# How the squares for the three grouped norms in the projection rounds are formed and split into high and low parts on the Scalar and Vector engines

A Trainium2 kernel in raw Bass, reviewed for correctness before it was run.

## The reference

~~~python
import math
import jax, jax.numpy as jnp
from jax import lax
import numpy as np
D_MODEL = 1024
BATCH = 1
SEQ = 1024
DEPTH = 1
D_MIX = D_MODEL
A_GROUPS = 8
A_GROUP_DIM = 64
A_WIDTH = A_GROUPS * A_GROUP_DIM
A_CONV = 3
DN_HEADS = 4
DN_HEAD_DIM = 128
DN_WIDTH = DN_HEADS * DN_HEAD_DIM
DN_CONV = 4
CHUNK = 64
D_FF = 2816
FF_CONV = 3
P_IN = 3 * A_WIDTH + 4 * DN_WIDTH + 2 * DN_HEADS
N_MOD = 6
EPS = 1e-6
kernel_name = "hybrid_shortconv_gdn_convffn_adaln"
def rmsnorm(x, w):
    xf = x.astype(jnp.float32)
    y = xf * lax.rsqrt(jnp.mean(xf * xf, axis=-1, keepdims=True) + EPS)
    return (y * w.astype(jnp.float32)).astype(x.dtype)
def l2norm(x):
    xf = x.astype(jnp.float32)
    return xf * lax.rsqrt(jnp.sum(xf * xf, axis=-1, keepdims=True) + EPS)
def causal_dwconv(x, w):
    width, ch = w.shape
    return lax.conv_general_dilated(
        x, w[:, None, :].astype(x.dtype), window_strides=(1,), padding=[(width - 1, 0)],
        dimension_numbers=('NWC', 'WIO', 'NWC'), feature_group_count=ch)
def to_chunks(t):
    b, l, h = t.shape[:3]
    t = t.reshape(b, l // CHUNK, CHUNK, h, *t.shape[3:])
    return jnp.moveaxis(t, 3, 1)
def gated_delta_rule(q, k, v, g, beta):
    b, l, h, dk = q.shape
    dv = v.shape[-1]
    q, k, v, g, beta = (to_chunks(t) for t in (q * dk ** -0.5, k, v, g, beta))
    g = jnp.cumsum(g, axis=-1)
    pos = jnp.arange(CHUNK)
    causal = pos[:, None] >= pos[None, :]
    strict = pos[:, None] > pos[None, :]
    gdiff = jnp.where(causal, g[..., :, None] - g[..., None, :], 0.0)
    decay = jnp.where(causal, jnp.exp(gdiff), 0.0)
    k_beta = k * beta[..., None]
    lower = jnp.where(strict, jnp.einsum('bhncd,bhnsd->bhncs', k_beta, k) * decay, 0.0)
    rhs = jnp.concatenate([v * beta[..., None], k_beta * jnp.exp(g)[..., None]], axis=-1)
    sol = lax.linalg.triangular_solve(lower, rhs, left_side=True, lower=True, unit_diagonal=True)
    u, w = sol[..., :dv], sol[..., dv:]
    intra = jnp.where(causal, jnp.einsum('bhncd,bhnsd->bhncs', q, k) * decay, 0.0)
    q_dec = q * jnp.exp(g)[..., None]
    k_dec = k * jnp.exp(g[..., -1:] - g)[..., None]
    chunk_decay = jnp.exp(g[..., -1])
    def step(state, inp):
        u_i, w_i, q_i, k_i, a_i, cd_i = inp
        v_new = u_i - jnp.einsum('bhcd,bhde->bhce', w_i, state)
        o_i = jnp.einsum('bhcd,bhde->bhce', q_i, state) + jnp.einsum('bhcs,bhse->bhce', a_i, v_new)
        state = state * cd_i[..., None, None] + jnp.einsum('bhcd,bhce->bhde', k_i, v_new)
        return state, o_i
    xs = tuple(jnp.moveaxis(t, 2, 0) for t in (u, w, q_dec, k_dec, intra, chunk_decay))
    state0 = jnp.zeros((b, h, dk, dv), jnp.float32)
    _, o = lax.scan(step, state0, xs)
    return jnp.transpose(o, (1, 0, 3, 2, 4)).reshape(b, l, h, dv)
def setup_inputs(seed: int = 0) -> dict:
    key = jax.random.key(seed)
    ks = jax.random.split(key, 20)
    f32 = jnp.float32
    def nrm(k, shape, s):
        return jax.random.normal(k, shape, f32) * s
    def gain(k, shape):
        return 1.0 + 0.02 * jax.random.normal(k, shape, f32)
    dt = jnp.exp(jax.random.uniform(ks[10], (DEPTH, DN_HEADS), f32, math.log(1e-3), math.log(1e-1)))
    return {
        'x': nrm(ks[0], (BATCH, SEQ, D_MODEL), 1.0),
        'c': nrm(ks[1], (BATCH, D_MODEL), 1.0),
        'ada_w': nrm(ks[2], (DEPTH, D_MODEL, N_MOD * D_MODEL), 0.5 * D_MODEL ** -0.5),
        'ada_b': nrm(ks[3], (DEPTH, N_MOD * D_MODEL), 0.02),
        'norm1_w': gain(ks[4], (DEPTH, D_MODEL)),
        'w_in': nrm(ks[5], (DEPTH, D_MODEL, P_IN), D_MODEL ** -0.5),
        'conv_a_w': nrm(ks[6], (DEPTH, A_CONV, A_WIDTH), A_CONV ** -0.5),
        'norm_a_w': gain(ks[7], (DEPTH, A_WIDTH)),
        'conv_qkv_w': nrm(ks[8], (DEPTH, DN_CONV, 3 * DN_WIDTH), DN_CONV ** -0.5),
        'a_log': jnp.log(jax.random.uniform(ks[9], (DEPTH, DN_HEADS), f32, 1.0, 16.0)),
        'dt_bias': dt + jnp.log(-jnp.expm1(-dt)),
        'norm_dn_w': gain(ks[11], (DEPTH, DN_HEAD_DIM)),
        'w_out': nrm(ks[12], (DEPTH, D_MIX, D_MODEL), D_MIX ** -0.5),
        'norm2_w': gain(ks[13], (DEPTH, D_MODEL)),
        'w_up': nrm(ks[14], (DEPTH, D_MODEL, 2 * D_FF), D_MODEL ** -0.5),
        'conv_ff_w': nrm(ks[15], (DEPTH, FF_CONV, 2 * D_FF), FF_CONV ** -0.5),
        'w_down': nrm(ks[16], (DEPTH, D_FF, D_MODEL), D_FF ** -0.5),
        'norm_f_w': gain(ks[17], (D_MODEL,)),
    }
def reference(x, c, ada_w, ada_b, norm1_w, w_in, conv_a_w, norm_a_w, conv_qkv_w, a_log,
              dt_bias, norm_dn_w, w_out, norm2_w, w_up, conv_ff_w, w_down, norm_f_w):
    b, l, _ = x.shape
    cut = np.cumsum([A_WIDTH, A_WIDTH, A_WIDTH, 3 * DN_WIDTH, DN_WIDTH, DN_HEADS]).tolist()
    c_act = jax.nn.silu(c)
    for i in range(DEPTH):
        mod = (c_act @ ada_w[i] + ada_b[i])[:, None, :]
        sh1, sc1, gt1, sh2, sc2, gt2 = jnp.split(mod, N_MOD, axis=-1)
        h = rmsnorm(x, norm1_w[i]) * (1.0 + sc1) + sh1
        p = h @ w_in[i]
        a_b, a_c, a_x, qkv, z, beta_logit, alpha = jnp.split(p, cut, axis=-1)
        ya = a_b * causal_dwconv(a_c * a_x, conv_a_w[i])
        ya = rmsnorm(ya.reshape(b, l, A_GROUPS, A_GROUP_DIM),
                     norm_a_w[i].reshape(A_GROUPS, A_GROUP_DIM)).reshape(b, l, A_WIDTH)
        qkv = jax.nn.silu(causal_dwconv(qkv, conv_qkv_w[i]))
        q, k, v = jnp.split(qkv.reshape(b, l, 3 * DN_HEADS, DN_HEAD_DIM), 3, axis=2)
        beta = jax.nn.sigmoid(beta_logit.astype(jnp.float32))
        g = -jnp.exp(a_log[i].astype(jnp.float32)) * jax.nn.softplus(
            alpha.astype(jnp.float32) + dt_bias[i].astype(jnp.float32))
        o = gated_delta_rule(l2norm(q), l2norm(k), v.astype(jnp.float32), g, beta).astype(x.dtype)
        o = rmsnorm(o, norm_dn_w[i]) * jax.nn.silu(z.reshape(b, l, DN_HEADS, DN_HEAD_DIM))
        yb = o.reshape(b, l, DN_WIDTH)
        y = jnp.concatenate([ya, yb], axis=-1) @ w_out[i]
        x = x + gt1 * y
        h = rmsnorm(x, norm2_w[i]) * (1.0 + sc2) + sh2
        gate, up = jnp.split(causal_dwconv(h @ w_up[i], conv_ff_w[i]), 2, axis=-1)
        x = x + gt2 * ((jax.nn.silu(gate) * up) @ w_down[i])
    return rmsnorm(x, norm_f_w)
_drawn_inputs = setup_inputs
def setup_inputs(seed=0):
    import zlib
    import numpy as np
    out = dict(_drawn_inputs(seed))
    spreads = {}
    factors = {'norm1_w': 6.676,
     'norm_a_w': 8.0,
     'a_log': 3.026,
     'norm_dn_w': 8.0,
     'norm2_w': 8.0,
     'norm_f_w': 2.887}
    for name, (base, spread) in spreads.items():
        noise = np.random.default_rng([zlib.crc32(name.encode()), seed]).standard_normal(out[name].shape)
        drawn = base * np.exp(spread * noise) if base else spread * noise
        out[name] = __import__('jax').numpy.asarray(drawn.astype(out[name].dtype))
    for name, factor in factors.items():
        out[name] = (out[name] * factor).astype(out[name].dtype)
    return out
~~~

## The kernel before

This version passed the check below.

Parts that the change does not touch are left out, as marked.

~~~python
import math
from contextlib import ExitStack
import concourse.bass as bass
from concourse import mybir
F32 = mybir.dt.float32
F32R = mybir.dt.float32r
ALU = mybir.AluOpType
ACT = mybir.ActivationFunctionType
AX_X = mybir.AxisListType.X
P = 128
KIB = 1024
BANK = 512
def ds(start, n):
    return bass.ds(start, n)
def build_program(nc, x, c, ada_w, ada_b, norm1_w, w_in, conv_a_w, norm_a_w, conv_qkv_w, a_log,
                  dt_bias, norm_dn_w, w_out, norm2_w, w_up, conv_ff_w, w_down, norm_f_w, out):
    L, D = x.shape[1], x.shape[2]
    DFF = w_down.shape[1]
    AW = conv_a_w.shape[2]
    DNW = conv_qkv_w.shape[2] // 3
    NH = a_log.shape[1]
    KT = D // P
    TT = L // P
    AT = AW // P
    FT = DFF // P
    NMOD = ada_b.shape[1] // D
    EPS = 1e-6
    GROUP = 64
    LEVELS = 7
    assert (L, D, AT, NH, DNW) == (1024, 1024, 4, 4, NH * P) and FT % 2 == 0
    ctx = ExitStack()
    with ctx:
# ... lines 33 to 40 left out
        h = sb("h", o_h, [TT, 2, KT, P], F32R)
        q_t = sb("q_t", o_q, [NH, L])
        k_t = sb("k_t", o_k, [NH, L])
        v_t = sb("v_t", o_v, [NH, L])
        z_t = sb("z_t", o_z, [NH, L])
        a_t = sb("a_t", o_a, [AT, L])
        cursor = [o_c]
        def small(name, shape, dt=F32):
# ... lines 49 to 60 left out
        NA_ROWS = KT * 3 + NMOD * KT + AT + 1 + 3 * AT
        NB_ROWS = 4 * 3 * NH + 2 * FT
        NC_ROWS = 2 * 2 * FT
# ... lines 64 to 97 left out
        WSLOTS = 3
        w_split = sb("w_split", o_w, [WSLOTS, 2, KT, P], F32R)
        w_raw = sb("w_raw", o_w + 24 * KIB, [WSLOTS, KT, P])
        cx = sb("cx", o_w + 36 * KIB, [L])
        sq = sb("sq", o_w + 40 * KIB, [L])
        sq_hi = sb("sq_hi", o_w + 36 * KIB, [L], F32R)
        sq_lo = sb("sq_lo", o_w + 40 * KIB, [L], F32R)
        ada_raw = sb("ada_raw", o_w + 44 * KIB, [2, KT, P])
        ada_sum = small("ada_sum", [6, P])
        def dn(name, n, slots=None):
            shape = [NH, P] if slots is None else [slots, NH, P]
            return sb(name, o_w + 2 * n * KIB, shape)
        kc = dn("kc", 0)
# ... lines 111 to 149 left out
        ps = ctx.enter_context(nc.psum_tensor("ps", [P, 8, BANK], F32))
        def bank(n, count=1, width=None):
            v = ps[:, n:n + count, :].rearrange("p b n -> p (b n)")
            return v if width is None else v.rearrange("p (q n) -> p q n", n=width)
        def sem(name):
            return ctx.enter_context(nc.semaphore(name))
        def sems(name, count):
            return [sem(f"{name}{n}") for n in range(count)]
        class s:
# ... lines 159 to 195 left out
            dn_r = sem("dn_r")
            dn_egb = sem("dn_egb")
            dn_kg = sem("dn_kg")
            dn_o = sem("dn_o")
            dn_qd = sem("dn_qd")
            ya_hi = sem("ya_hi")
            ya_lo = sem("ya_lo")
            wo_hi = sem("wo_hi")
            yb_hi = sem("yb_hi")
            yb_lo = sem("yb_lo")
            stat_mm = sem("stat_mm")
            gates_ready = sem("gates_ready")
            masks_ready = sem("masks_ready")
            gate_row_ready = sem("gate_row_ready")
            wo_gated = sem("wo_gated")
            wg_hi = sem("wg_hi")
            wu_hi = sem("wu_hi")
            wd_gated = sem("wd_gated")
            wd_hi = sem("wd_hi")
            act_hi = sem("act_hi")
            act_lo = sem("act_lo")
            act_past_wait = sem("act_past_wait")
            norm_inv = sem("norm_inv")
            norm_rstd = sem("norm_rstd")
            norm_ss = sem("norm_ss")
            norm_hf = sem("norm_hf")
            gates_in = sem("gates_in")
            gate_act = sem("gate_act")
            stat_ln = sem("stat_ln")
            stat_rs = sem("stat_rs")
            sq_raw = sem("sq_raw")
            sq_hi_done = sem("sq_hi_done")
            ax_taken = sem("ax_taken")
            cx_ready = sem("cx_ready")
            conv_tapped = sem("conv_tapped")
            ya_raw = sem("ya_raw")
            k_norm = sem("k_norm")
            conv_step = sem("conv_step")
            silu_done = sem("silu_done")
            ya_norm = sem("ya_norm")
            q_norm = sem("q_norm")
            z_taken = sems("z_taken", 2)
            dn_p_b = sem("dn_p_b")
            dn_gb = sem("dn_gb")
            dn_kt = sem("dn_kt")
            dn_cum = sem("dn_cum")
            dn_a = sem("dn_a")
            dn_rr = sem("dn_rr")
            dn_dec = sem("dn_dec")
            dn_kdec = sem("dn_kdec")
            dn_o_copied = sem("dn_o_copied")
            dn_t1 = sem("dn_t1")
            dn_t1_copied = sem("dn_t1_copied")
            dn_b = sem("dn_b")
            dn_v = sem("dn_v")
            dn_um_copied = sem("dn_um_copied")
            gate_mm = sem("gate_mm")
            dn_al = sem("dn_al")
            yb_rs_used = sem("yb_rs_used")
            osq_ready = sem("osq_ready")
            ostat_mm = sem("ostat_mm")
            ostat_ln = sem("ostat_ln")
            ostat_rs = sem("ostat_rs")
            yb_ready = sem("yb_ready")
            out_a_mm = sem("out_a_mm")
            x2_out = sem("x2_out")
            norm_turned = sem("norm_turned")
            gate_tile_mm = sem("gate_tile_mm")
            ff_tapped = sem("ff_tapped")
            cg_conv = sem("cg_conv")
            cg_silu = sem("cg_silu")
            down_tile_mm = sem("down_tile_mm")
            up_tile_mm = sem("up_tile_mm")
            act_ready = sem("act_ready")
            x2_mlp = sem("x2_mlp")
            rows_turned = sem("rows_turned")
            norm_ms = sem("norm_ms")
            norm_xn = sem("norm_xn")
            ada_acc = sem("ada_acc")
            ada_first_mm = sem("ada_first_mm")
            mod_step = sem("mod_step")
            ba_rows_ready = sem("ba_rows_ready")
            ba_turned = sem("ba_turned")
            gate_step = sem("gate_step")
            sq_ready = sem("sq_ready")
            mod_taken = sem("mod_taken")
            dn_p_a = sem("dn_p_a")
            dn_t_a = sem("dn_t_a")
            dn_t_b = sem("dn_t_b")
            dn_kk = sem("dn_kk")
            dn_s = sem("dn_s")
            dn_vn = sem("dn_vn")
            dn_st = sem("dn_st")
            diag_ready = sem("diag_ready")
            out_mm = sem("out_mm")
            norm_step = sem("norm_step")
            cg_step = sem("cg_step")
            cu_step = sem("cu_step")
            cu_conv = sem("cu_conv")
        def rows(ap):
            return ap.rearrange("a (r n) -> (a r) n", n=P)
        x_pairs = x.rearrange("b (t p) d -> p (b t) d", p=P)
        out_rows = out.rearrange("b (t p) d -> (b t) p d", p=P)
        ada_v = ada_w.rearrange("o (k p) n -> p (o k) n", p=P)
        win_v = w_in.rearrange("o (k p) n -> p (o k) n", p=P)
        wup_v = w_up.rearrange("o (k p) n -> p (o k) n", p=P)
        wout_v = w_out.rearrange("o (k p) n -> p (o k) n", p=P)
        wdown_v = w_down.rearrange("o (k p) n -> p (o k) n", p=P)
        C_C, C_N1, C_N2, C_ADAB = 0, KT, 2 * KT, 3 * KT
        C_NA = C_ADAB + NMOD * KT
        C_DN = C_NA + AT
        C_CA = C_DN + 1
        C_QKV, C_FF2 = 0, 4 * 3 * NH
        SH1, SC1, GT1, SH2, SC2, GT2 = (m * KT for m in range(6))
        N1, N2, NF = 0, TT, 2 * TT
        UNITS = 2 * KT
        TH = TT // 2
        M2, LO2 = UNITS, UNITS // 2
        TURN_BANKS = 5
        BA_BANK = [7, 0]
        def x_rows(tt):
            return x_lo4[:, tt, :] if tt < TH else x_hi4[:, tt - TH, :]
        def unit(store, part, u):
            half = u // KT
            return store[:, half * TH:(half + 1) * TH, part, u % KT, :]
        def hf_unit(u):
            return hf[:, u % KT, :].rearrange("p (t n) -> p t n", n=P)
        AX, AC, AB, Q, K, V, Z = range(7)
        NPOS = 7
        W_BASE = [2 * AW, AW, 0, 3 * AW, 3 * AW + DNW, 3 * AW + 2 * DNW, 3 * AW + 3 * DNW]
        W_SLOT = [0, 1, 2, 0, 1, 2, 1]
        USES = [W_SLOT.count(n) for n in range(WSLOTS)]
        T_BANK = [0, 2, 0, 2, 0, 2, 0]
        ADA_AFTER = {AX: [0], AC: [1], AB: [2], Q: [3], K: [4, 5], V: [6, 7]}
        def ada_columns_of(b):
            return ada_sum[:, b, :] if b < 6 else ada_raw[:, b % 2, 0, :]
        def use(pos, j):
            slot = W_SLOT[pos]
# ... lines 334 to 340 left out
        def slot_free(pos, j):
# ... lines 342 to 344 left out
            last = max(p for p in range(NPOS) if W_SLOT[p] == W_SLOT[pos])
            return nth(last, j) - NPOS if pos == AX else j * NPOS
        A_LEVELS = [1]
        B_LEVELS = list(range(2, LEVELS))
        LA, LB = len(A_LEVELS), len(B_LEVELS)
        (A_DIAG, A_SUM, A_DIFF, A_MIN, A_KDIFF, A_MASK, A_LT0, A_LT, A_M0, A_UM, A_ATT, A_KD,
         A_CDEC) = range(1, 14)
        A_STEPS = A_CDEC
        B_STEPS = 3 * LB - 1
# ... lines 354 to 369 left out
        def _(sp):
            def load_x(n):
                sp.dma_start(x_lo4[:, 2 * n:2 * n + 2, :] if n < 2 else x_hi4[:, 2 * n - 4:2 * n - 2, :],
                             x_pairs[:, 2 * n:2 * n + 2, :]).then_inc(x_in(2 * n), 16)
            sp.dma_start(rows_a[0:KT, :], rows(c)).then_inc(s.rows_in, 16)
# ... lines 375 to 401 left out
            def load_w(pos, j):
                slot = W_SLOT[pos]
                columns = win_v[:, :, W_BASE[pos]:W_BASE[pos] + NH * P][:, :, ds(j * P, P)]
                if pos == AX and isinstance(j, int) and j == 0:
                    sp.wait_ge(s.cols_ready, 3)
                else:
                    wait(s.w_lo_done, slot_free(pos, j))
                sp.dma_start(w_raw[:, slot, :, :],
                             columns).then_inc(raw_in(slot), 16)
            def load_ada(b, j):
                first = GT1 * P + (j * 8 + b) * P
                if b < 2:
                    wait(s.ada_mm, j)
                else:
                    wait(s.ada_summed, j * 8 + b - 1)
                sp.dma_start(ada_raw[:, b % 2, :, :],
# ... lines 418 to 437 left out
            for tt in range(0, TT, 2):
                sp.wait_ge(*((s.dn_kc, TT) if tt < TH else (s.dn_vc, TT)))
                sp.dma_start(x2[:, tt:tt + 2, :], x_pairs[:, tt:tt + 2, :]).then_inc(x_in(tt), 16)
            sp.wait_ge(s.dn_over, 1)
# ... lines 442 to 467 left out
        def _(pool):
# ... lines 469 to 534 left out
            def dn_a(n, slot):
# ... lines 536 to 538 left out
                wait_reuse(pool, s.dn_o, n - 1)
                pool.tensor_tensor(qd[:, slot, :, :], q_t[:, :, ds(n * P, P)], egb[:, :, :],
                                   ALU.mult).then_inc(s.dn_qd, 1)
            def ya_lo(k):
                pool.wait_ge(s.ya_hi, k + 1)
                pool.tensor_tensor(h[:, :, 1, ds(k, 1), :].rearrange("p t a n -> p (a t) n"),
                                   a_t[:, ds(k, 1), :].rearrange("p a (t n) -> p (a t) n", n=P),
                                   h[:, :, 0, ds(k, 1), :].bitcast(F32).rearrange("p t a n -> p (a t) n"),
                                   ALU.subtract).then_inc(s.ya_lo, 1)
# ... lines 548 to 550 left out
            def yb_lo(hd):
                pool.wait_ge(s.yb_hi, hd + 1)
                pool.tensor_tensor(h[:, :, 1, AT + hd, :], q_t[:, hd, :].rearrange("p (t n) -> p t n", n=P),
                                   h[:, :, 0, AT + hd, :].bitcast(F32), ALU.subtract).then_inc(s.yb_lo, 1)
            pool.wait_ge(s.stat_mm, 3 * NH)
            pool.wait_ge(s.gates_ready, 1)
            built(pool.memset(level_mask[:, :, :], 0.0))
            for lev in range(LEVELS):
                b = 1 << lev
                nb = P // (2 * b)
                low = b if lev else 0
                m = level_mask[:, lev, :].rearrange("p (a h n) -> p a h n", h=2, n=b)[:, :, 0 if lev else 1, :]
                built(pool.memset(m, 1.0))
                built(pool.affine_select(out=m, in_=m, compare_op=ALU.is_ge, fill=0.0, base=-low,
# ... lines 565 to 620 left out
        def _(act):
# ... lines 622 to 625 left out
            def proj_hi(pos, j, free=None):
                slot = W_SLOT[pos]
                wait(raw_in(slot), 16 * use(pos, j))
                if free is not None:
                    wait(s.tile_mm, free)
                act.activation(w_split[:, slot, 0, :, :], w_raw[:, slot, :, :], ACT.Copy).then_inc(s.w_hi_done, 1)
            wait(s.cols_ready, 1)
            act.activation(c_act[:, :], col_a[:, C_C:C_C + KT], ACT.Silu).then_inc(s.c_act_ready, 1)
# ... lines 634 to 637 left out
            for tt in range(TT):
                wait(x_in(tt), 16)
                if tt >= 2:
                    wait(s.norm_ss, N1 + tt - 1)
                act.activation(squares[:, tt % 2, :], x_rows(tt), ACT.Square,
                               accum_out=ss[:, tt:tt + 1]).then_inc(s.norm_ss, 1)
                if tt % 2 and tt > 1:
                    root(tt // 2 - 1)
            root(TT // 2 - 1)
            proj_hi(AX, 0)
            for u in range(UNITS):
                wait(s.norm_hf, u + 1)
                act.activation(unit(h, 0, u), hf_unit(u), ACT.Copy).then_inc(s.norm_hi, 1)
            wait(s.gates_in, 1)
            act.activation(tmp_g[:, :, :], tmp_g[:, :, :], ACT.Exp).then_inc(s.gate_act, 1)
            act.activation(beta[:, :, :], ba[:, :, 0:NH], ACT.Exp, scale=-1.0).then_inc(s.gate_act, 1)
            wait(s.gate_rows_in, 32)
            act.activation(gate_rows[:, 0, :], gate_rows[:, 0, :], ACT.Exp).then_inc(s.gate_act, 1)
            wait(s.gate_act, 1)
            act.activation(tmp_g[:, :, :], tmp_g[:, :, :], ACT.Ln, bias=one_col[:, 0:1]).then_inc(s.gate_act, 1)
            def tap(dst, src, weights, col, done):
                act.activation(dst, src, ACT.Copy, scale=weights[:, ds(col, 1)]).then_inc(done, 1)
            def inverse_norm(n, scale, bias):
                wait(s.stat_mm, n + 1)
                act.activation(sq[:, :], bank(4, 2), ACT.Ln, bias=eps_col[:, 0:1], scale=scale).then_inc(s.stat_ln, 1)
                wait(s.stat_ln, n + 1)
                if bias is None:
                    act.activation(sq[:, :], sq[:, :], ACT.Exp, scale=-0.5).then_inc(s.stat_rs, 1)
                else:
                    act.activation(sq[:, :], sq[:, :], ACT.Exp, scale=-0.5, bias=bias[:, 0:1]).then_inc(s.stat_rs, 1)
            def flat(store, j):
                return store[:, ds(j, 1), :].rearrange("p a n -> p (a n)")
            def squares_of(store, j, n):
                act.activation(sq[:, :], flat(store, j), ACT.Square).then_inc(s.sq_raw, 1)
                wait(s.sq_raw, 3 * j + n + 1)
                act.activation(sq_hi[:, :], sq[:, :], ACT.Copy).then_inc(s.sq_hi_done, 1)
            def proj_round(j, last):
                proj_hi(AC, j, j * NPOS)
                wait(s.tile_mm, j * NPOS + 1)
                act.activation(flat(a_t, j), bank(T_BANK[AX], 2), ACT.Copy).then_inc(s.ax_taken, 1)
                proj_hi(AB, j)
                wait(s.cx_ready, j + 1)
                tap(flat(a_t, j), cx[:, :], col_a, C_CA + 2 * AT + j, s.conv_tapped)
                proj_hi(Q, j)
                wait(s.ya_raw, j + 1)
                wait(s.k_norm, j)
                squares_of(a_t, j, 0)
                proj_hi(K, j, j * NPOS + 2)
                wait(s.tile_mm, j * NPOS + 4)
                tap(flat(q_t, j), bank(T_BANK[Q], 2), col_b, C_QKV + 3 * 3 * NH + j, s.conv_tapped)
                inverse_norm(3 * j, 1.0 / GROUP, None)
                proj_hi(V, j)
                wait(s.conv_step, 11 * j + 5)
                act.activation(flat(q_t, j), flat(q_t, j), ACT.Silu).then_inc(s.silu_done, 1)
                wait(s.silu_done, 3 * j + 1)
                wait(s.ya_norm, j + 1)
                squares_of(q_t, j, 1)
                wait(s.tile_mm, j * NPOS + 5)
                tap(flat(k_t, j), bank(T_BANK[K], 2), col_b, C_QKV + 3 * 3 * NH + NH + j, s.conv_tapped)
                inverse_norm(3 * j + 1, 1.0, qscale_col)
                proj_hi(Z, j)
                wait(s.conv_step, 11 * j + 8)
                act.activation(flat(k_t, j), flat(k_t, j), ACT.Silu).then_inc(s.silu_done, 1)
                wait(s.silu_done, 3 * j + 2)
                wait(s.q_norm, j + 1)
                squares_of(k_t, j, 2)
                wait(s.tile_mm, j * NPOS + 6)
                tap(flat(v_t, j), bank(T_BANK[V], 2), col_b, C_QKV + 3 * 3 * NH + 2 * NH + j, s.conv_tapped)
                inverse_norm(3 * j + 2, 1.0, None)
                if not last:
                    proj_hi(AX, j + 1)
                wait(s.conv_step, 11 * j + 11)
                act.activation(flat(v_t, j), flat(v_t, j), ACT.Silu).then_inc(s.silu_done, 1)
                wait(s.tile_mm, j * NPOS + 7)
                for half in range(2):
                    act.activation(flat(z_t, j)[:, half * BANK:(half + 1) * BANK], bank(T_BANK[Z] + half),
                                   ACT.Silu).then_inc(s.z_taken[half], 1)
            with act.Fori(0, NH - 1) as j:
                proj_round(j, False)
            proj_round(NH - 1, True)
            def dn_vc(n):
                wait_reuse(act, s.dn_r, n)
                act.activation(vc[:, :, :], v_t[:, :, ds(n * P, P)], ACT.Copy).then_inc(s.dn_vc, 1)
            def dn_step(n, slot, a, b, c):
                if a:
                    wait_reuse(act, s.dn_p_b, LB * (n - 1))
                    act.activation(lt[:, slot, :, :], g[:, ds(n, 1), :].rearrange("p a h -> p (a h)").unsqueeze(2)
                                   .to_broadcast([P, NH, P]), ACT.Copy).then_inc(s.dn_gb, 1)
                    wait_reuse(act, s.dn_kt, n)
                    wait_reuse(act, s.dn_kg, n)
                    act.activation(kc[:, :, :], k_t[:, :, ds(n * P, P)], ACT.Copy).then_inc(s.dn_kc, 1)
                    act.wait_ge(s.dn_cum, n + 1)
                    wait_reuse(act, s.dn_qd, n)
                    wait_reuse(act, s.dn_a, n * A_STEPS)
                    act.activation(egb[:, :, :], bank(0, 1, P), ACT.Exp).then_inc(s.dn_egb, 1)
                if c:
                    act.wait_ge(s.dn_r, n - 1)
                    act.activation(rr[:, :, :], bank(6, 1, P), ACT.Copy).then_inc(s.dn_rr, 1)
                if b:
                    dn_vc(n - 1)
# ... lines 738 to 742 left out
                if c:
                    act.wait_ge(s.dn_o, n - 1)
                    act.activation(q_t[:, :, ds((n - 2) * P, P)], bank(7, 1, P), ACT.Copy).then_inc(s.dn_o_copied, 1)
                if a:
                    act.wait_ge(s.dn_t1, n + 1)
                    act.activation(tm[:, slot, :, :], bank(0, 1, P), ACT.Copy).then_inc(s.dn_t1_copied, 1)
                if b:
                    act.wait_ge(s.dn_b, (n - 1) * B_STEPS + 3 * (LB - 1))
                    wait_reuse(act, s.dn_v, n - 1)
                    act.activation(um_done[:, :, 0:P // 2], um[:, 1 - slot, :, 0:P // 2],
                                   ACT.Copy).then_inc(s.dn_um_copied, 1)
            def ya_hi(k):
                act.activation(h[:, :, 0, ds(k, 1), :].rearrange("p t a n -> p (a t) n"),
                               a_t[:, ds(k, 1), :].rearrange("p a (t n) -> p (a t) n", n=P),
                               ACT.Copy).then_inc(s.ya_hi, 1)
            def wo_hi(k):
                wait(s.wo_gated, k + 1)
                act.activation(wo_part(k)[:, 0, :].rearrange("p (a n) -> p a n", n=BANK), wo_raw_of(k),
                               ACT.Copy).then_inc(s.wo_hi, 1)
            wait(s.tile_mm, NH * NPOS)
            wait(s.ada_mm, NH)
# ... lines 764 to 766 left out
            dn_step(0, 0, True, False, False)
            wait(s.silu_done, 3 * NH)
            dn_step(1, 1, True, True, False)
            wait(s.gate_mm, 1)
            act.activation(gate_row[:, :], bank(6, 2), ACT.Copy).then_inc(s.gate_row_ready, 1)
            ya_hi(0)
            with act.Fori(0, TT // 2 - 1) as i:
# ... lines 774 to 790 left out
            for pair in range(NH // 2):
                heads = (2 * pair, 2 * pair + 1)
                for hd in heads:
                    if pair:
                        wait(s.yb_rs_used, hd - 1)
                    act.activation(osq[:, hd % 2, :], q_t[:, hd, :], ACT.Square).then_inc(s.osq_ready, 1)
                for hd in heads:
                    wait(s.ostat_mm, hd + 1)
# ... lines 799 to 804 left out
                for hd in heads:
                    wait(s.yb_ready, hd + 1)
                    act.activation(h[:, :, 0, AT + hd, :], q_t[:, hd, :].rearrange("p (t n) -> p t n", n=P),
                                   ACT.Copy).then_inc(s.yb_hi, 1)
                if pair == 0:
                    wo_hi(4)
# ... lines 811 to 815 left out
            wait(s.wg_raw_in, 16)
            act.activation(wg_split[:, 0, :, :], wg_raw[:, :, :], ACT.Copy).then_inc(s.wg_hi, 1)
            wait(s.wu_raw_in, 16)
            act.activation(wu_split[:, 0, :, :], wu_raw[:, :, :], ACT.Copy).then_inc(s.wu_hi, 1)
            wait(s.ya_lo, AT)
            for tt in range(TT + 1):
                if tt < TT:
                    wait(s.x2_out, 2 * TT + 2 * (tt + 1))
                    if tt >= 2:
                        wait(s.norm_turned, M2 + tt - 1)
                    act.activation(xn2[:, tt % 2, :], x2[:, tt, :], ACT.Square,
                                   accum_out=ss[:, tt:tt + 1]).then_inc(s.norm_ss, 1)
                    wait(s.norm_inv, N2 + tt + 1)
                    act.activation(rstd[:, tt:tt + 1], var[:, tt:tt + 1], ACT.Sqrt).then_inc(s.norm_rstd, 1)
                if tt >= 1:
                    t = tt - 1
                    wait(s.norm_hf, M2 + t + 1)
                    act.activation(h[:, t, 0, :, :], hf2[:, t % 2, :, :], ACT.Copy).then_inc(s.norm_hi, 1)
            wait(s.gate_mm, 2)
            act.activation(gate2_row[:, :], bank(2, 2), ACT.Copy).then_inc(s.gate_row_ready, 1)
            def mlp_pair(i, first, last):
                for u in range(2):
# ... lines 838 to 841 left out
                    if more:
                        wait(s.wg_raw_in, 16 * (f + 2))
                        act.activation(wg_split[:, 0, :, :], wg_raw[:, :, :], ACT.Copy).then_inc(s.wg_hi, 1)
                    wait(s.cg_conv, f + 1)
                    act.activation(cg[:, :], cg[:, :], ACT.Silu).then_inc(s.cg_silu, 1)
                    if u == 0 and not first:
                        wait(s.down_tile_mm, i * 2 * TT)
                    wait(s.wd_gated, f + 1)
                    act.activation(wd_split[:, u, 0, :], wd_raw[:, :], ACT.Copy).then_inc(s.wd_hi, 1)
                    wait(s.up_tile_mm, f + 1)
                    tap(cu[:, :], bank(2, 2), col_b, C_FF2 + FT + f, s.ff_tapped)
                    if more:
                        wait(s.wu_raw_in, 16 * (f + 2))
                        act.activation(wu_split[:, 0, :, :], wu_raw[:, :, :], ACT.Copy).then_inc(s.wu_hi, 1)
                    wait(s.act_ready, f + 1)
                    act.activation(act_split[:, u, 0, :], cg[:, :], ACT.Copy).then_inc(s.act_hi, 1)
                    wait(s.act_lo, f + 1)
            mlp_pair(0, True, False)
# ... lines 860 to 862 left out
            for tt in range(TT):
                wait(s.x2_mlp, FT // 2 * 2 * TT - 2 * TT + 2 * (tt + 1))
                if tt:
                    wait(s.norm_ss, NF + tt)
                act.activation(cg[:, :], x2[:, tt, :], ACT.Square, accum_out=ss[:, tt:tt + 1]).then_inc(s.norm_ss, 1)
                wait(s.norm_inv, NF + tt + 1)
                act.activation(rstd[:, tt:tt + 1], var[:, tt:tt + 1], ACT.Sqrt).then_inc(s.norm_rstd, 1)
        @block.vector
        def _(dve):
# ... lines 872 to 909 left out
            for u in range(UNITS + 2):
                k = u % KT
                if u < UNITS:
# ... lines 913 to 917 left out
                    elif u >= KT:
                        dve.wait_ge(s.norm_lo if u % 2 == 0 else s.norm_lo_odd, (u - KT) // 2 + 1)
                    dve.tensor_scalar(hf[:, k, :], bank(2 + u % TURN_BANKS), scale1[:, k:k + 1],
                                      mod[:, SH1 + k:SH1 + k + 1], ALU.mult, ALU.add).then_inc(s.norm_hf, 1)
# ... lines 922 to 938 left out
            dve.tensor_scalar(tmp_m[:, :, :], ba[:, :, NH:2 * NH], 0.0, None, ALU.max).then_inc(s.gate_step, 1)
            dve.scalar_tensor_tensor(out=tmp_g[:, :, :], in0=ba[:, :, NH:2 * NH], scalar=-1.0,
                                     in1=ba[:, :, NH:2 * NH], op0=ALU.mult, op1=ALU.min).then_inc(s.gates_in, 1)
            dve.wait_ge(s.gate_act, 4)
            dve.tensor_scalar(beta[:, :, :], beta[:, :, :], 1.0, None, ALU.add).then_inc(s.gate_step, 1)
            dve.tensor_tensor(tmp_g[:, :, :], tmp_g[:, :, :], tmp_m[:, :, :], ALU.add).then_inc(s.gate_step, 1)
            dve.wait_ge(s.gate_step, 4)
            dve.reciprocal(beta[:, :, :], beta[:, :, :]).then_inc(s.gate_step, 1)
            dve.wait_ge(s.gate_step, 5)
            dve.scalar_tensor_tensor(out=g[:, :, :], in0=tmp_g[:, :, :], scalar=-1.0,
                                     in1=gate_rows[:, 0:1, :].to_broadcast([P, TT, NH]), op0=ALU.mult,
                                     op1=ALU.mult).then_inc(s.gate_step, 1)
            dve.wait_ge(s.gate_step, 6)
            dve.tensor_scalar(neg_dn_w[:, :], col_a[:, C_DN:C_DN + 1], -1.0, None, ALU.mult).then_inc(s.gate_step, 1)
            dve.wait_ge(s.gate_step, 7)
            dve.tensor_scalar(neg_beta[:, :, :], beta[:, :, :], -1.0, None, ALU.mult).then_inc(s.gates_ready, 1)
            def flat(store, j):
                return store[:, ds(j, 1), :].rearrange("p a n -> p (a n)")
            def conv_tap(dst, src, weight, lag, done):
                dve.scalar_tensor_tensor(out=dst[:, lag:L], in0=src[:, 0:L - lag], scalar=weight,
                                         in1=dst[:, lag:L], op0=ALU.mult, op1=ALU.add).then_inc(done, 1)
            def conv4(j, dst, src, kind):
                col = C_QKV + kind * NH + j
                steps = 11 * j + 2 + 3 * kind
                dve.wait_ge(s.conv_tapped, 4 * j + 2 + kind)
                conv_tap(dst, src, col_b[:, ds(col + 2 * 3 * NH, 1)], 1, s.conv_step)
                dve.wait_ge(s.conv_step, steps + 1)
                conv_tap(dst, src, col_b[:, ds(col + 3 * NH, 1)], 2, s.conv_step)
                dve.wait_ge(s.conv_step, steps + 2)
                conv_tap(dst, src, col_b[:, ds(col, 1)], 3, s.conv_step)
            def squares_lo(n):
                dve.wait_ge(s.sq_hi_done, n + 1)
                dve.tensor_tensor(sq_lo[:, :], sq[:, :], sq_hi[:, :].bitcast(F32),
                                  ALU.subtract).then_inc(s.sq_ready, 1)
            def proj_round(j):
                dve.wait_ge(s.ax_taken, j + 1)
                dve.wait_ge(s.tile_mm, j * NPOS + 2)
                dve.tensor_tensor(cx[:, :], bank(T_BANK[AC], 2), flat(a_t, j), ALU.mult).then_inc(s.cx_ready, 1)
                dve.wait_ge(s.conv_tapped, 4 * j + 1)
                conv_tap(flat(a_t, j), cx[:, :], col_a[:, ds(C_CA + AT + j, 1)], 1, s.conv_step)
                dve.wait_ge(s.conv_step, 11 * j + 1)
                conv_tap(flat(a_t, j), cx[:, :], col_a[:, ds(C_CA + j, 1)], 2, s.conv_step)
                dve.wait_ge(s.conv_step, 11 * j + 2)
                dve.wait_ge(s.tile_mm, j * NPOS + 3)
                dve.tensor_tensor(flat(a_t, j), bank(T_BANK[AB], 2), flat(a_t, j), ALU.mult).then_inc(s.ya_raw, 1)
                squares_lo(3 * j)
                conv4(j, flat(q_t, j), bank(T_BANK[Q], 2), 0)
                dve.wait_ge(s.stat_rs, 3 * j + 1)
                dve.scalar_tensor_tensor(out=flat(a_t, j), in0=flat(a_t, j), scalar=col_a[:, ds(C_NA + j, 1)],
                                         in1=sq[:, :], op0=ALU.mult, op1=ALU.mult).then_inc(s.ya_norm, 1)
                squares_lo(3 * j + 1)
                conv4(j, flat(k_t, j), bank(T_BANK[K], 2), 1)
                dve.wait_ge(s.stat_rs, 3 * j + 2)
                dve.tensor_tensor(flat(q_t, j), flat(q_t, j), sq[:, :], ALU.mult).then_inc(s.q_norm, 1)
                squares_lo(3 * j + 2)
                conv4(j, flat(v_t, j), bank(T_BANK[V], 2), 2)
                dve.wait_ge(s.stat_rs, 3 * j + 3)
                dve.tensor_tensor(flat(k_t, j), flat(k_t, j), sq[:, :], ALU.mult).then_inc(s.k_norm, 1)
                dve.wait_ge(s.ada_mm, j + 1)
                dve.tensor_tensor(mod[:, ds(GT1 + j * 8, 8)], bank(6)[:, 0:8],
                                  col_a[:, ds(C_ADAB + GT1 + j * 8, 8)], ALU.add).then_inc(s.mod_taken, 1)
            with dve.Fori(0, NH) as j:
                proj_round(j)
            dve.wait_ge(s.mod_taken, NH)
            dve.scalar_tensor_tensor(out=scale2[:, :], in0=mod[:, SC2:SC2 + KT], scalar=1.0,
                                     in1=col_a[:, C_N2:C_N2 + KT], op0=ALU.add,
                                     op1=ALU.mult).then_inc(s.mod_step, 1)
            def by_head(t):
                return t.unsqueeze(2).to_broadcast([P, NH, P])
            def chunk_cols(t, n):
                return t[:, ds(n, 1), :].rearrange("p a h -> p (a h)")
            def all_heads(t):
                return t[:, :].unsqueeze(1).to_broadcast([P, NH, P])
            def level(lev, n, index, count, slot, pm, p_bank, t_bank, p_mm, t_mm, sem, steps, part):
                mm_count = n * count + index + 1
                done = n * steps + 3 * index
                if part == "P":
                    dve.wait_ge(p_mm, mm_count)
                    if sem is s.dn_al and index == 0:
                        dve.wait_ge(s.dn_a, n * A_STEPS + A_UM)
                    dve.tensor_tensor(pm[:, :, :], bank(p_bank, 1, P),
                                      level_mask[:, lev:lev + 1, :].to_broadcast([P, NH, P]),
                                      ALU.mult).then_inc(sem, 1)
                    return
                dve.wait_ge(t_mm, mm_count)
                u = halves(um[:, slot, :, :], lev)[:, 1, :, :]
                u_update = compact(bank(t_bank)[:, 2 * P:4 * P], lev)
                if lev < LEVELS - 1:
# ... lines 1027 to 1029 left out
                    dve.tensor_tensor(u, u, u_update, ALU.subtract).then_inc(sem, 1)
                else:
                    wait_reuse(dve, s.dn_v, n)
                    dve.tensor_tensor(halves(um_done[:, :, :], lev)[:, 1, :, :], u, u_update,
# ... lines 1034 to 1139 left out
            def yb(hd):
                dve.wait_ge(s.ostat_rs, hd + 1)
                dve.scalar_tensor_tensor(out=q_t[:, hd, :], in0=q_t[:, hd, :], scalar=neg_dn_w[:, 0:1],
                                         in1=osq[:, hd % 2, :], op0=ALU.mult, op1=ALU.mult).then_inc(s.yb_rs_used, 1)
                dve.wait_ge(s.yb_rs_used, hd + 1)
                dve.tensor_tensor(q_t[:, hd, :], q_t[:, hd, :], z_t[:, hd, :], ALU.mult).then_inc(s.yb_ready, 1)
            def drain_out(n):
                tt, half = n % (2 * TT) // 2, n % 2
                dve.wait_ge(s.out_mm, n + 1)
                if n < 2 * TT:
                    dve.wait_ge(x_in(tt), 32)
                else:
                    dve.wait_ge(s.x2_out, n - 2 * TT + 1)
                piece = x2[:, tt, half * BANK:(half + 1) * BANK]
                dve.tensor_tensor(piece, piece, bank(n % 4 if n < 2 * TT else n % 2), ALU.add).then_inc(s.x2_out, 1)
            def norm2_rows(tt):
                inverse_ms(tt, N2 + tt + 1)
# ... lines 1157 to 1228 left out
        def _(pe):
# ... lines 1230 to 1261 left out
            for blk in [4, 5, 6, 7, 0, 1, 2, 3, 8, 9, 10, 11, 12, 13, 14, 15]:
# ... lines 1263 to 1265 left out
                elif n == 1:
                    pe.wait_ge(s.ada_first_in[1], 16)
                else:
                    pe.wait_ge(s.ada_acc, (n - 1) * KT)
                for k in range(KT if n == 1 else 1):
# ... lines 1271 to 1460 left out
            def out_tile(n):
# ... lines 1462 to 1470 left out
                if n % (2 * TT) == 0:
                    pe.wait_ge(s.wo_lo, 4 * (group + 1))
                    pe.wait_ge(*((s.ya_lo, AT) if group == 0 else (s.yb_lo, NH)))
                dst = bank(n % 4 if group == 0 else n % 2)
                cols = slice(half * BANK, (half + 1) * BANK)
# ... lines 1476 to 1532 left out
            def last_down(i):
# ... lines 1534 to 1544 left out
                for n in range(2 * TT):
                    if n >= 8:
                        pe.wait_ge(s.x2_mlp, i * 2 * TT + n - 7)
                    down_tile(n, bank((4 + n) % 8), (1,) if n < 8 else (0, 1)).then_inc(s.down_tile_mm, 1)
            def up_tile(f, frees):
                pe.wait_ge(s.wu_lo, f + 1)
# ... lines 1551 to 1568 left out
_INS = ['x', 'c', 'ada_w', 'ada_b', 'norm1_w', 'w_in', 'conv_a_w', 'norm_a_w', 'conv_qkv_w', 'a_log',
        'dt_bias', 'norm_dn_w', 'w_out', 'norm2_w', 'w_up', 'conv_ff_w', 'w_down', 'norm_f_w']
def kernel(**inputs):
# ... lines 1572 to 1577 left out
    for name in _INS:
        a = _np.ascontiguousarray(inputs[name])
        arrays[f"in_{name}_dram"] = a
        args.append(nc.dram_tensor(f"in_{name}_dram", a.shape, _mybir.dt.from_np(a.dtype), kind="ExternalInput").ap())
    shape = inputs['x'].shape
    args.append(nc.dram_tensor("out_0_dram", shape, _mybir.dt.float32, kind="ExternalOutput").ap())
# ... lines 1584 to 1587 left out
~~~

## The change

The change takes one full-width pass per norm off the Scalar engine. That engine now writes the rounded high part `sq_hi` directly with a Square, instead of squaring into `sq` and then copying. The Vector engine forms the fp32 square in `sq` itself and subtracts `sq_hi` to get `sq_lo`. The two squares can run side by side, and the semaphore `sq_raw` becomes a Vector-only counter.

~~~diff
--- before.py
+++ after.py
@@ -222,9 +222,8 @@
             gates_in = sem("gates_in")
             gate_act = sem("gate_act")
             stat_ln = sem("stat_ln")
             stat_rs = sem("stat_rs")
-            sq_raw = sem("sq_raw")
             sq_hi_done = sem("sq_hi_done")
             ax_taken = sem("ax_taken")
             cx_ready = sem("cx_ready")
             conv_tapped = sem("conv_tapped")
@@ -276,8 +275,9 @@
             mod_step = sem("mod_step")
             ba_rows_ready = sem("ba_rows_ready")
             ba_turned = sem("ba_turned")
             gate_step = sem("gate_step")
+            sq_raw = sem("sq_raw")
             sq_ready = sem("sq_ready")
             mod_taken = sem("mod_taken")
             dn_p_a = sem("dn_p_a")
             dn_t_a = sem("dn_t_a")
@@ -667,11 +667,9 @@
                     act.activation(sq[:, :], sq[:, :], ACT.Exp, scale=-0.5, bias=bias[:, 0:1]).then_inc(s.stat_rs, 1)
             def flat(store, j):
                 return store[:, ds(j, 1), :].rearrange("p a n -> p (a n)")
             def squares_of(store, j, n):
-                act.activation(sq[:, :], flat(store, j), ACT.Square).then_inc(s.sq_raw, 1)
-                wait(s.sq_raw, 3 * j + n + 1)
-                act.activation(sq_hi[:, :], sq[:, :], ACT.Copy).then_inc(s.sq_hi_done, 1)
+                act.activation(sq_hi[:, :], flat(store, j), ACT.Square).then_inc(s.sq_hi_done, 1)
             def proj_round(j, last):
                 proj_hi(AC, j, j * NPOS)
                 wait(s.tile_mm, j * NPOS + 1)
                 act.activation(flat(a_t, j), bank(T_BANK[AX], 2), ACT.Copy).then_inc(s.ax_taken, 1)
@@ -965,10 +963,16 @@
                 dve.wait_ge(s.conv_step, steps + 1)
                 conv_tap(dst, src, col_b[:, ds(col + 3 * NH, 1)], 2, s.conv_step)
                 dve.wait_ge(s.conv_step, steps + 2)
                 conv_tap(dst, src, col_b[:, ds(col, 1)], 3, s.conv_step)
-            def squares_lo(n):
-                dve.wait_ge(s.sq_hi_done, n + 1)
+            def squares_lo(store, j, n):
+                if n:
+                    dve.wait_ge(s.silu_done, 3 * j + n)
+                else:
+                    dve.wait_ge(s.ya_raw, j + 1)
+                dve.tensor_tensor(sq[:, :], flat(store, j), flat(store, j), ALU.mult).then_inc(s.sq_raw, 1)
+                dve.wait_ge(s.sq_raw, 3 * j + n + 1)
+                dve.wait_ge(s.sq_hi_done, 3 * j + n + 1)
                 dve.tensor_tensor(sq_lo[:, :], sq[:, :], sq_hi[:, :].bitcast(F32),
                                   ALU.subtract).then_inc(s.sq_ready, 1)
             def proj_round(j):
                 dve.wait_ge(s.ax_taken, j + 1)
@@ -980,18 +984,18 @@
                 conv_tap(flat(a_t, j), cx[:, :], col_a[:, ds(C_CA + j, 1)], 2, s.conv_step)
                 dve.wait_ge(s.conv_step, 11 * j + 2)
                 dve.wait_ge(s.tile_mm, j * NPOS + 3)
                 dve.tensor_tensor(flat(a_t, j), bank(T_BANK[AB], 2), flat(a_t, j), ALU.mult).then_inc(s.ya_raw, 1)
-                squares_lo(3 * j)
+                squares_lo(a_t, j, 0)
                 conv4(j, flat(q_t, j), bank(T_BANK[Q], 2), 0)
                 dve.wait_ge(s.stat_rs, 3 * j + 1)
                 dve.scalar_tensor_tensor(out=flat(a_t, j), in0=flat(a_t, j), scalar=col_a[:, ds(C_NA + j, 1)],
                                          in1=sq[:, :], op0=ALU.mult, op1=ALU.mult).then_inc(s.ya_norm, 1)
-                squares_lo(3 * j + 1)
+                squares_lo(q_t, j, 1)
                 conv4(j, flat(k_t, j), bank(T_BANK[K], 2), 1)
                 dve.wait_ge(s.stat_rs, 3 * j + 2)
                 dve.tensor_tensor(flat(q_t, j), flat(q_t, j), sq[:, :], ALU.mult).then_inc(s.q_norm, 1)
-                squares_lo(3 * j + 2)
+                squares_lo(k_t, j, 2)
                 conv4(j, flat(v_t, j), bank(T_BANK[V], 2), 2)
                 dve.wait_ge(s.stat_rs, 3 * j + 3)
                 dve.tensor_tensor(flat(k_t, j), flat(k_t, j), sq[:, :], ALU.mult).then_inc(s.k_norm, 1)
                 dve.wait_ge(s.ada_mm, j + 1)
~~~

## The check

The check is the build for the chip, then a run in the instruction-level simulator with its race detector on. The run must end, and the outputs must be finite and agree with the reference within bounds. The ways it can end:

A. it passes
B. a data race: two accesses to the same memory (SBUF, PSUM or DRAM) that nothing orders, a PSUM bank conflict among them
C. a semaphore race: a wait that different increments can meet, or an increment or clear that is not ordered with a wait and can change what the wait sees
D. deadlock or hang: instructions wait on each other for ever, whether the build finds the cycle, the simulator stops, or the run times out
E. NaN or inf turns up in an output or on the way
F. wrong values: finite, but they differ from the reference by more than the check allows
G. a read of memory that was never written or still holds another tile's data, or an access out of bounds
H. the build refuses the kernel: no space, an operand or instruction that the hardware rules do not allow, or a check of the builder such as low-precision accumulation
I. the chip stops the program with an error

## The review, before the run

**Aliases.** `sq_lo` lies on `sq` (40 KiB) and `sq_hi` lies on `cx` (36 KiB). Moving a writer between engines therefore matters for both addresses.

**`sq_hi` over `cx`, n=0.** ACT waits `s.ya_raw, j + 1`. DVE raises it only after waiting `s.conv_step, 11 * j + 2`, so both DVE taps of `cx` are finished. The ACT tap of `cx` was awaited through `conv_tapped`. The next round's `cx` write waits `ax_taken`, which ACT raises after `inverse_norm(3 * j + 2)` and its `stat_mm` wait. Safe.

**`sq_hi`, n=1 and n=2.** The earlier readers are the PE statistics matmul and the DVE subtraction. ACT has passed `wait(s.stat_mm, n + 1)` in the preceding `inverse_norm`. PE's result depends on the completed split. Safe.

**`sq`, read after write.** DVE writes `sq`, waits `s.sq_raw, 3 * j + n + 1`, then waits `sq_hi_done` with the same count, then subtracts. `sq_raw` rises three times per round for four rounds, so the targets 1 to 12 are exact, with one producer.

**`sq` against ACT and PE.** ACT now touches `sq` only in `inverse_norm`, after `stat_mm`, which follows the DVE split. Before each new square, DVE has already passed `stat_rs` for the previous norm. That wait covers ACT's Exp and, behind it, PE's reads of `sq_lo`.

**`sq`, write after read on DVE.** This place deserves the least trust. The `ya_norm` instruction reads `sq`, and the next DVE compute instruction overwrites `sq` with q². The wait between them is `silu_done, 3 * j + 1`. ACT raises that after `conv_step, 11 * j + 5`, which does not depend on `ya_norm`. The pair `q_norm` then k² has the same shape.

The old guards, `wait(s.ya_norm, j + 1)` and `wait(s.q_norm, j + 1)`, still sit on ACT, which no longer writes the square into `sq`. Only DVE program order is left. The Vector queue is strict FIFO, and the Trainium skill's VectorE page says a next op does not start until the pipe empties. Its measured same-engine hazard is read-after-write, which the code does guard. An earlier read followed by a later write in one in-order queue should count as ordered. A detector that demanded a completion wait here too would report a race. For n=0 of later rounds, many DVE instructions and a wait on DVE's own `ya_raw` lie between.

**Inputs of the squares.**
- `a_t` is awaited by `ya_raw, j + 1`.
- `q_t` is awaited by `silu_done` 3j+1 and `k_t` by 3j+2. ACT raises q, k, v in that order, three per round.
- The normalising writes to these tensors come after `sq_hi_done` and `stat_rs`, so ACT's Square has finished reading.

**Deadlock.** The new cross-engine wait, `silu_done` 3j+n, precedes `sq_hi_done` 3j+n+1 in ACT's own program, and DVE already had to wait for the latter. The other new waits are on earlier DVE instructions. No cycle is added.

**Semaphores.** Moving the `sq_raw` declaration removes one and adds one, so the total is unchanged. ACT no longer refers to it. Every semaphore involved has a single producing engine.

**Numerics.** `sq_hi` is the rounded Scalar square and `sq_lo` is the DVE product minus `sq_hi`. The sum restores the DVE product up to rounding of the low part, even if the two engines differ in the last bit. The Square input and output are finite.

**Build rules.** Both inputs of the new multiply are the same SBUF slice, so they start in the same quadrant. An F32R output from an ACT activation is already used for `h` and `w_split`. `ds(j, 1)` slices on DVE are used elsewhere. No new memory is allocated.

Chances: A 70, B 21, C 2, D 2, E 1, F 2, G 1, H 1, I 0.

Forecast: A

## The result

The version failed with a data race.

~~~text
RaceCondition: Single-core race (core 0)
WRITE(sq_102) without proper synchronization with prior op READ(sq_102) which is DVE instruction #83, but this WRITE is only synchronized with DVE instructions through #82.
Prior Instruction I-2091 : DVE TensorScalarPtr out=[dt.float32@a_t_54_set:R[DVE_tmp_2000][[4096, 128], [1, 1024]]] in=[dt.float32@a_t_54_set:R[DVE_tmp_2000][[4096, 128], [1, 1024]], dt.float32@col_a_62_set:R[DVE_tmp_2096][[89, 128], [1, 1]], dt.float32@sq_102_set:[[1024, 128], [1, 1024]]] op0=AluOpType.mult reverse0=False op1=AluOpType.mult reverse1=False apply_transpose=False is_tensor_scalar_addr=False is_scalar_tensor_tensor=True is_tensor_tensor_scan=False negate_second_output=False  update:S[ya_norm]++1
Current Instruction I-2099 : DVE TensorTensor out=[dt.float32@sq_102_set:[[1024, 128], [1, 1024]]] in=[dt.float32@q_t_50_set:R[DVE_tmp_2100][[4096, 128], [1, 1024]], dt.float32@q_t_50_set:R[DVE_tmp_2100][[4096, 128], [1, 1024]]] op=AluOpType.mult  update:S[sq_raw]++1
~~~

## The repair

A later version passed the same check. Against the failing version:

~~~diff
--- before.py
+++ after.py
@@ -959,22 +959,20 @@
                 col = C_QKV + kind * NH + j
                 steps = 11 * j + 2 + 3 * kind
                 dve.wait_ge(s.conv_tapped, 4 * j + 2 + kind)
                 conv_tap(dst, src, col_b[:, ds(col + 2 * 3 * NH, 1)], 1, s.conv_step)
                 dve.wait_ge(s.conv_step, steps + 1)
                 conv_tap(dst, src, col_b[:, ds(col + 3 * NH, 1)], 2, s.conv_step)
                 dve.wait_ge(s.conv_step, steps + 2)
                 conv_tap(dst, src, col_b[:, ds(col, 1)], 3, s.conv_step)
             def squares_lo(store, j, n):
-                if n:
-                    dve.wait_ge(s.silu_done, 3 * j + n)
-                else:
-                    dve.wait_ge(s.ya_raw, j + 1)
+                dve.wait_ge(*((s.ya_raw, j + 1), (s.silu_done, 3 * j + 1), (s.silu_done, 3 * j + 2))[n])
+                dve.wait_ge(*((s.k_norm, j), (s.ya_norm, j + 1), (s.q_norm, j + 1))[n])
                 dve.tensor_tensor(sq[:, :], flat(store, j), flat(store, j), ALU.mult).then_inc(s.sq_raw, 1)
                 dve.wait_ge(s.sq_raw, 3 * j + n + 1)
                 dve.wait_ge(s.sq_hi_done, 3 * j + n + 1)
                 dve.tensor_tensor(sq_lo[:, :], sq[:, :], sq_hi[:, :].bitcast(F32),
                                   ALU.subtract).then_inc(s.sq_ready, 1)
             def proj_round(j):
                 dve.wait_ge(s.ax_taken, j + 1)
                 dve.wait_ge(s.tile_mm, j * NPOS + 2)
                 dve.tensor_tensor(cx[:, :], bank(T_BANK[AC], 2), flat(a_t, j), ALU.mult).then_inc(s.cx_ready, 1)
~~~

## Why

**The fault.** The Vector engine overwrites `sq` while nothing shows that its own preceding read of `sq` has completed. The read is in `proj_round`: the instruction with `in1=sq[:, :]` that ends in `.then_inc(s.ya_norm, 1)`. The next DVE compute instruction is the new first compute line of `squares_lo(q_t, j, 1)`: `dve.tensor_tensor(sq[:, :], flat(store, j), flat(store, j), ALU.mult).then_inc(s.sq_raw, 1)`. The tool names this pair. The prior instruction updates `S[ya_norm]`, the current one updates `S[sq_raw]` and reads `q_t` twice.

**Where the missing count comes from.** The only wait between the two is `silu_done >= 3 * j + 1`. ACT raises that with the Silu on `q_t`, which it issues after `wait(s.conv_step, 11 * j + 5)`. Per round, `conv_step` rises by two for the `a_t` taps and then by three for `q_t`. So 11j + 5 is the last `q_t` tap, the last DVE compute instruction before the `ya_norm` one. The write is therefore known to follow that tap and nothing later. This matches "only synchronized with DVE instructions through #82", with the unsynchronised read at #83. That #82 is the tap is a reading of the code; the message does not name it.

**Why the earlier version passed.** ACT wrote the square into `sq`, and ACT ran `wait(s.ya_norm, j + 1)` before `squares_of(q_t, j, 1)`. The DVE write of `sq_lo` came after `sq_hi_done`, so it inherited that wait. The change moved the first overwrite of `sq` to DVE and put it ahead of the `sq_hi_done` wait. The guard stayed on ACT, where it no longer covered the writer.

**A second place of the same shape.** For n = 2, the `q_norm` instruction reads `sq`, and the square of `k_t` follows after `silu_done >= 3 * j + 2`. ACT raises that after `conv_step` 11j + 8, the last `k_t` tap, which precedes `q_norm`. The printed message reports only the first pair.

**The repair.** The line that cures it is `dve.wait_ge(*((s.k_norm, j), (s.ya_norm, j + 1), (s.q_norm, j + 1))[n])`. For n = 1 and n = 2, the semaphore awaited is raised by the instruction that reads `sq`, once per round, so j + 1 proves this round's read complete. This is a real order between read and write. It cannot deadlock, because each awaited increment comes from an earlier instruction of the same queue.

The other new line, with `s.ya_raw` and the two `s.silu_done` values, restates the old `if n` / `else` as a tuple. Its waits are unchanged, and it has nothing to do with the fault.

**What is not settled.** For n = 0 the repair waits for `k_norm >= j`, the previous round's read; on the first trip that is zero and holds at once. The failing code already waited there for `ya_raw >= j + 1`, raised by a DVE instruction later than that read. If the checker takes a completed instruction to cover all earlier ones of its engine, as "through #82" suggests, this wait is spare. No run without it is shown. Moving the `sq_hi_done` wait ahead of the square should also restore the order through ACT, but that is not run.

## On a chip

Harm on a chip is not shown. The Trainium skill's PSUM page calls the Vector queue strict FIFO. Its VectorE page measures stale data for a same-engine read-after-write without a semaphore, but gives no measurement of a read followed by an overwrite. The VectorE page also says an instruction that is not held starts before the pipe is empty, so it does not prove this pair safe either.

## The review in hindsight

The review found the exact pair, wrote "Only DVE program order is left", and gave B 21, then chose A. The wrong step was "An earlier read followed by a later write in one in-order queue should count as ordered." That was assumed from the FIFO and pipe-drain statements, although the VectorE page says the drain is no data-visibility fence and that an unheld op starts earlier.

The kernel itself showed places where program order on one engine was not relied on for buffer reuse. ACT runs `wait(s.norm_ss, N1 + tt - 1)` on its own counter before it writes `squares[:, tt % 2, :]` again, which is a write after a write. The old chain `ya_norm` to ACT to `sq_hi_done` to the DVE write was also an explicit order, and the change put the new write of `sq` ahead of it. The review traced `silu_done` back to `conv_step` 11j + 5 and saw that it misses `ya_norm`. That trace, with program order not counted as an order, gives the pair in the tool's message.

## What to carry to other kernels

When a write moves from one engine to another, give the new engine the waits that protected its buffer too; a guard left on the old engine does not cover the moved write unless a wait ahead of that write carries it across. Treat a read followed by an overwrite on the same engine as unordered until a wait that proves the read complete, directly or through another engine, or an explicit drain stands between them. Trace each wait back to the last instruction it proves complete and compare that with the buffer's last reader. Check the order of waits inside a helper as well, since a wait placed after the write cannot cover it.
